# A change to a kernel

A Trainium2 kernel in Tile. Each change is traced through the code before it is run; then its result is given, and at the end why.

## The inputs

From the reference program:

~~~python
D_MODEL = 1024
BATCH = 1
SEQ = 2048
DEPTH = 1
MIX_W = D_MODEL
POOL_W = MIX_W // 2
POOL_GROUPS = 4
POOL_GC = POOL_W // POOL_GROUPS
POOL_WINDOWS = (2, 4, 8, 16)
RWKV_C = MIX_W - POOL_W
HEAD_N = 64
N_HEAD = RWKV_C // HEAD_N
DECAY_LORA = 64
ICLR_LORA = 64
GATE_LORA = 128
SHIFT_COLS = 3 * RWKV_C + DECAY_LORA + ICLR_LORA + GATE_LORA
IN_COLS = POOL_W + SHIFT_COLS
D_FF = ((8 * D_MODEL // 3 + 255) // 256) * 256
RMS_EPS = 1e-6
GN_EPS = 64e-5
kernel_name = "hybrid_pool_rwkv7_adaln_block"
_drawn_inputs = setup_inputs
def setup_inputs(seed: int = 0) -> dict:
    key = jax.random.key(seed)
    ks = iter(jax.random.split(key, 32))
    f32 = jnp.float32
    nrm = lambda shape, s: jax.random.normal(next(ks), shape, f32) * s
    uni = lambda shape, lo, hi: jax.random.uniform(next(ks), shape, f32, lo, hi)
    L, D, C = DEPTH, D_MODEL, RWKV_C
    return {
        "x": nrm((BATCH, SEQ, D), 1.0),
        "c": nrm((BATCH, D), 1.0),
        "ada_w": nrm((L, D, 6 * D), D ** -0.5),
        "ada_b": nrm((L, 6 * D), 0.02),
        "norm1_g": 1.0 + nrm((L, D), 0.02),
        "w_in": nrm((L, D, IN_COLS), D ** -0.5),
        "mu_shift": uni((L, SHIFT_COLS), 0.05, 0.95),
        "pool_w": nrm((L, POOL_GROUPS, POOL_GC, POOL_GC), POOL_GC ** -0.5),
        "pool_scale": 1.0 + nrm((L, POOL_W), 0.1),
        "w0": uni((L, C), -6.0, -1.0),
        "w_decay_up": nrm((L, DECAY_LORA, C), 0.5 * DECAY_LORA ** -0.5),
        "a0": nrm((L, C), 0.1),
        "w_iclr_up": nrm((L, ICLR_LORA, C), 0.5 * ICLR_LORA ** -0.5),
        "w_gate_up": nrm((L, GATE_LORA, C), GATE_LORA ** -0.5),
        "k_k": 0.85 + nrm((L, C), 0.02),
        "k_a": 1.0 + nrm((L, C), 0.02),
        "r_k": nrm((L, C), 0.1),
        "lnx_w": 1.0 + nrm((L, C), 0.02),
        "lnx_b": nrm((L, C), 0.02),
        "w_out": nrm((L, MIX_W, D), MIX_W ** -0.5),
        "norm2_g": 1.0 + nrm((L, D), 0.02),
        "w_ffn_gu": nrm((L, D, 2 * D_FF), D ** -0.5),
        "w_ffn_down": nrm((L, D_FF, D), D_FF ** -0.5),
        "final_g": 1.0 + nrm((D,), 0.02),
    }
def setup_inputs(seed=0):
    import zlib
    import numpy as np
    out = dict(_drawn_inputs(seed))
    spreads = {}
    factors = {'norm1_g': 4.846,
     'w_decay_up': 10.176,
     'a0': 5.698,
     'k_a': 3.525,
     'lnx_w': 200.0,
     'lnx_b': 200.0,
     'norm2_g': 20.513,
     'final_g': 24.374,
     'pool_scale': 6.029,
     'k_k': 64.0}
    for name, (base, spread) in spreads.items():
        noise = np.random.default_rng([zlib.crc32(name.encode()), seed]).standard_normal(out[name].shape)
        drawn = base * np.exp(spread * noise) if base else spread * noise
        out[name] = __import__('jax').numpy.asarray(drawn.astype(out[name].dtype))
    for name, factor in factors.items():
        out[name] = (out[name] * factor).astype(out[name].dtype)
    return out
~~~

## The kernel

This version passes the check below.

~~~python
import math
import concourse.bass as bass
import concourse.tile as tile
from concourse import mybir
F32 = mybir.dt.float32
F32R = mybir.dt.float32r
AF = mybir.ActivationFunctionType
ALU = mybir.AluOpType
PSUM = bass.MemoryType.PSUM
DRAM = bass.MemoryType.DRAM
D = 1024
T = 2048
KT = D // 128
TB = 512
NB = T // TB
CH = 64
NC = TB // CH
FT = 22
NZ = 18
WINS = (2, 4, 8, 16)
DEC = -0.5 * math.exp(-0.5)
COLS = {}
_o = 0
for _n, _w in (
    ("c", 8), ("n1", 8), ("n2", 8), ("fg", 8), ("ab", 48), ("mu", 14), ("ps", 4), ("w0", 4), ("a0", 4),
    ("kk", 4), ("ka", 4), ("rk", 4), ("lw", 4), ("lb", 4),
):
    COLS[_n] = (_o, _w)
    _o += _w
NCOLS = _o
CONSTS = {}
_o = 0
for _n, _w in (("id", 128), ("gm", 128), ("sm", 512), ("ic", 64)):
    CONSTS[_n] = (_o, _w)
    _o += _w
NCONST = _o
OUT_PLAN = (
    ((0, 0, 512), (0, 512, 1024)),
    ((1, 0, 512), (0, 1024, 1536)),
    ((1, 512, 1024),),
    ((1, 1024, 1536), (0, 1536, 2048)),
    ((1, 1536, 1792), (1, 1792, 2048)),
)
OUT_ORDER = [o for step in OUT_PLAN for o in step]
def build(tc, io):
    nc = tc.nc
    V, S, G, P, Q = nc.vector, nc.scalar, nc.gpsimd, nc.tensor, nc.sync
    dram = tc.alloc_tile_pool(name="dram", bufs=1, space=DRAM)
    keep = tc.alloc_tile_pool(name="keep", bufs=1)
    wp = tc.alloc_tile_pool(name="wp", bufs=1)
    col = keep.tile([128, NCOLS], F32, name="col")
    Q.dma_start(col, io["cols"])
    cst = keep.tile([128, NCONST], F32, name="cst")
    Q.dma_start(cst, io["consts"])
    def C(n):
        o, w = CONSTS[n]
        return cst[:, o : o + w]
    def K(n, i=None):
        o, w = COLS[n]
        return col[:, o : o + w] if i is None else col[:, o + i : o + i + 1]
    ident = C("id")
    one1 = keep.tile([128, 1], F32, name="one1")
    G.memset(one1, 1.0)
    sums = keep.tile([128, 3, 128], F32R, name="sums")
    raw = wp.tile([128, 8, 128], F32, tag="wraw", bufs=3, name="sums0")
    Q.dma_start(raw[:, 0:2, :], io["sums"])
    S.copy(sums[:, 0:2, :], raw[:, 0:2, :])
    S.activation(sums[:, 2, :], ident, AF.Identity, bias=1.0, scale=0.0)
    bd, cmat, ones = (sums[:, i, :] for i in range(3))
    dAR = [dram.tile([NC, 128, 4, 128], F32, name=f"dAR{b}") for b in range(NB)]
    dBH = [dram.tile([NC, 128, 4, 128], F32, name=f"dBH{b}") for b in range(NB)]
    dGM = [dram.tile([NC, 128, 4, 2, 128], F32, name=f"dGM{b}") for b in range(NB)]
    dN = [dram.tile([128, 32, 32], F32, name=f"dN{b}") for b in range(NB)]
    dV = dram.tile([128, 4, 64 + T], F32, name="dV")
    dBV = [dram.tile([128, 4, TB], F32, name=f"dBV{b}") for b in range(NB)]
    dG = [dram.tile([128, 4, TB], F32, name=f"dG{b}") for b in range(NB)]
    dPM = [dram.tile([128, 4, TB], F32, name=f"dPM{b}") for b in range(NB)]
    dX2 = [dram.tile([128, KT, TB], F32, name=f"dX2{b}") for b in range(NB)]
    pcs = keep.tile([128, NB * NC, 4], F32, name="pcs")
    def wload(src, n=8):
        raw = wp.tile([128, 8, 128], F32, tag="wraw", bufs=3, name="wraw")
        Q.dma_start(raw[:, :n, :], src)
        return raw
    def wsplit(raw, n=8):
        hi = wp.tile([128, 8, 128], F32R, tag="whi", bufs=2, name="whi")
        lo = wp.tile([128, 8, 128], F32R, tag="wlo", bufs=2, name="wlo")
        S.copy(hi[:, :n, :], raw[:, :n, :])
        V.tensor_tensor(lo[:, :n, :], raw[:, :n, :], hi[:, :n, :].bitcast(F32), op=ALU.subtract)
        return hi, lo
    def weights():
        srcs = []
        for b in range(NB):
            pool, rwkv = [0, 1, 2, 3], [16, 17] + [q + ct for ct in range(4) for q in (8, 4, 12)]
            srcs += [(io["w_in"][ct], 8) for ct in (pool + rwkv if b + 1 < NB else rwkv + pool)]
        for part, lo, hi in OUT_ORDER:
            srcs += [(io["w_out"][m][:, 4 * part : 4 * part + 4, :], 4) for m in range(KT)]
        for _ in range(NB):
            srcs += [(io["w_gu"][half * FT + f], 8) for f in range(FT) for half in range(2)]
            for m in range(KT):
                srcs += [(io["w_dn"][m][:, f : min(f + 8, FT), :], min(8, FT - f)) for f in range(0, FT, 8)]
        ahead = None
        for src, n in srcs:
            cur, ahead = ahead, wsplit(wload(src, n), n)
            if cur:
                yield cur
        yield ahead
    stream = weights()
    def mm3(ps, w, x, start, stop):
        P.matmul(ps, w[0], x[0], start=start, stop=False)
        P.matmul(ps, w[0], x[1], start=False, stop=False)
        P.matmul(ps, w[1], x[0], start=False, stop=stop)
    def mm2(ps, w, x):
        P.matmul(ps, w, x[0], start=True, stop=False)
        P.matmul(ps, w, x[1], start=False, stop=True)
    def parts(pool, tag, src, bufs, n=TB, eng=None):
        hi = pool.tile([128, n], F32R, tag=tag, name="hi", bufs=bufs)
        lo = pool.tile([128, n], F32R, tag=tag, name="lo", bufs=bufs)
        S.copy(hi, src)
        (eng or V).tensor_tensor(lo, src, hi.bitcast(F32), op=ALU.subtract)
        return hi, lo
    eps = keep.tile([128, 2], F32, name="eps")
    G.memset(eps[:, 0:1], 1e-6)
    G.memset(eps[:, 1:2], 64e-5)
    cact = keep.tile([128, 8], F32, name="cact")
    th8 = keep.tile([128, 8], F32, name="th8")
    S.activation(th8, K("c"), AF.Tanh, scale=0.5)
    V.scalar_tensor_tensor(th8, th8, 1.0, K("c"), op0=ALU.add, op1=ALU.mult)
    V.tensor_scalar(cact, th8, 0.5, None, op0=ALU.mult)
    omm = keep.tile([128, 14], F32, name="omm")
    V.tensor_scalar(omm, K("mu"), -1.0, 1.0, op0=ALU.mult, op1=ALU.add)
    halves = keep.tile([128, 16], F32, name="halves")
    w0h, a0h, kah, kao = (halves[:, 4 * i : 4 * i + 4] for i in range(4))
    V.tensor_scalar(w0h, K("w0"), 0.5, None, op0=ALU.mult)
    V.tensor_scalar(a0h, K("a0"), 0.5, None, op0=ALU.mult)
    V.tensor_scalar(kah, K("ka"), 0.5, None, op0=ALU.mult)
    V.tensor_scalar(kao, K("ka"), -0.5, 1.0, op0=ALU.mult, op1=ALU.add)
    mod = keep.tile([128, 48], F32, name="mod")
    gs = keep.tile([128, 16], F32, name="gs")
    G1, G2 = gs[:, 0:8], gs[:, 8:16]
    def ada_steps(acc, psum, ptag, pbufs, j, tile_of):
        for k in range(KT):
            w = tile_of(k)
            if k == 0:
                V.tensor_scalar(acc, w, cact[:, k : k + 1], None, op0=ALU.mult)
            else:
                V.scalar_tensor_tensor(acc, w, cact[:, k : k + 1], acc, op0=ALU.mult, op1=ALU.add)
            yield
        ps = psum.tile([128, TB], F32, tag=ptag, name="ada", bufs=pbufs)
        for m in range(8):
            P.matmul(ps[:, m : m + 1], acc[:, m * 128 : m * 128 + 128], one1, start=True, stop=True)
        V.tensor_tensor(mod[:, 8 * j : 8 * j + 8], ps[:, 0:8], K("ab")[:, 8 * j : 8 * j + 8], op=ALU.add)
    def rms_scale(pool, psum, ptag, pbufs, xs):
        acc = pool.tile([128, TB], F32, tag="acc", name="acc", bufs=1)
        for k in range(KT):
            if k == 0:
                S.square(acc, xs[k])
            else:
                sq = pool.tile([128, TB], F32, tag="nt", name="sq", bufs=2)
                S.square(sq, xs[k])
                G.tensor_tensor(acc, acc, sq, op=ALU.add)
        ps = psum.tile([128, TB], F32, tag=ptag, name="ms", bufs=pbufs)
        mm2(ps, ones, parts(pool, "hl2", acc, 2))
        rs = pool.tile([128, TB], F32, tag="rs", name="rs", bufs=1)
        S.activation(rs, ps, AF.Ln, bias=eps[:, 0:1], scale=1.0 / D)
        S.activation(rs, rs, AF.Exp, scale=-0.5)
        return rs
    def norm(xs, rs, gain):
        for k in range(KT):
            V.scalar_tensor_tensor(xs[k], xs[k], gain[:, k : k + 1], rs, op0=ALU.mult, op1=ALU.mult)
    def split(xs, shift, hh, hl):
        for k in range(KT):
            sh = shift[:, k : k + 1]
            S.activation(hh[:, k, :], xs[k], AF.Identity, bias=sh)
            V.scalar_tensor_tensor(hl[:, k, :], xs[k], sh, hh[:, k, :].bitcast(F32), op0=ALU.add, op1=ALU.subtract)
    def invert(pool, N):
        W = pool.tile([128, 32, 32], F32, name="W", bufs=1)
        G.memset(W, 0.0)
        G.memset(W.rearrange("p a b -> p (a b)")[:, 0:1024:33], 1.0)
        for t in range(31, 0, -1):
            n = 32 - t
            tmp = pool.tile([128, 256], F32, tag="itmp", name="itmp", bufs=2)
            tv = tmp[:, : t * n].rearrange("p (s c) -> p s c", c=n)
            V.tensor_tensor(
                tv,
                N[:, t, 0:t].unsqueeze(2).to_broadcast([128, t, n]),
                W[:, t, t:32].unsqueeze(1).to_broadcast([128, t, n]),
                op=ALU.mult,
            )
            V.tensor_tensor(W[:, 0:t, t:32], W[:, 0:t, t:32], tv, op=ALU.add)
        return W
    p0 = tc.alloc_tile_pool(name="p0", bufs=1, reuse_waits="tile")
    ps0 = tc.alloc_tile_pool(name="ps0", bufs=1, space=PSUM)
    def load_x(b):
        xs = []
        for k in range(KT):
            xt = p0.tile([128, TB], F32, tag="xt", name="xt", bufs=8)
            Q.dma_start(xt, io["xT"][k, :, b * TB : (b + 1) * TB])
            xs.append(xt)
        return xs
    def ada_first(j, tags):
        acc = p0.tile([128, 1024], F32, tag="W", name="aacc", bufs=1)
        big = []
        for i, tag in enumerate(tags):
            t = p0.tile([128, 4, 1024], F32, tag=tag, name="adaw")
            for k in range(4):
                Q.dma_start(t[:, k, :], io["ada"][j, 4 * i + k].rearrange("p a b -> p (a b)"))
            big.append(t)
        return ada_steps(acc, ps0, "lo", 2, j, lambda k: big[k // 4][:, k % 4, :])
    first = ada_first(1, ("hh", "hl"))
    xs = load_x(0)
    for _ in first:
        pass
    V.scalar_tensor_tensor(G1, mod[:, 8:16], 1.0, K("n1"), op0=ALU.add, op1=ALU.mult)
    first = ada_first(0, ("gm", "hh"))
    rs = rms_scale(p0, ps0, "lo", 2, xs)
    norm(xs, rs, G1)
    for _ in first:
        pass
    def ada_rest():
        for j in (2, 3, 4, 5):
            acc = p0.tile([128, 1024], F32, tag="W", name="aacc", bufs=1)
            yield from ada_steps(acc, ps0, "lo", 2, j, lambda k: wload(io["ada"][j, k]).rearrange("p a b -> p (a b)"))
        V.scalar_tensor_tensor(G2, mod[:, 32:40], 1.0, K("n2"), op0=ALU.add, op1=ALU.mult)
    rest = ada_rest()
    zv = p0.tile([128, 4, 64], F32, tag="tmp", name="zv", bufs=5)
    G.memset(zv, 0.0)
    Q.dma_start(dV[:, :, 0:64], zv)
    lw = wload(io["lora"]).rearrange("p a b -> p (a b)")
    lwh, lwl = parts(p0, "lw", lw, 2, n=1024)
    pw = p0.tile([128, 4, 128], F32, tag="tmp", name="pw", bufs=5)
    Q.dma_start(pw, io["poolw"])
    pwh, pwl = parts(p0, "pw", pw.rearrange("p a b -> p (a b)"), 2)
    carry = [p0.tile([128, 16], F32, name=f"carry{i}") for i in range(2)]
    halo = [p0.tile([128, 4, 16], F32, name=f"halo{i}") for i in range(2)]
    G.memset(carry[0], 0.0)
    G.memset(halo[0], 0.0)
    gmask = C("gm").unsqueeze(1).to_broadcast([128, 4, 128])
    for b in range(NB):
        hh = p0.tile([128, KT, TB], F32R, name="hh")
        hl = p0.tile([128, KT, TB], F32R, name="hl")
        split(xs, mod[:, 0:8], hh, hl)
        def project(ct):
            w = next(stream)
            ps = ps0.tile([128, TB], F32, tag="mm", name="z", bufs=4)
            for k in range(KT):
                mm3(ps, (w[0][:, k, :], w[1][:, k, :]), (hh[:, k, :], hl[:, k, :]), k == 0, k == KT - 1)
            if b >= 2:
                next(rest, None)
            return ps
        def tmp_tile(name):
            return p0.tile([128, TB], F32, tag="tmp", name=name, bufs=5)
        def small_psum(name):
            return ps0.tile([128, TB], F32, tag="lo", name=name, bufs=2)
        def shifted(ct, tag, bufs=1):
            j = ct - 4
            ps = project(ct)
            t1 = tmp_tile("t1")
            S.activation(t1, ps, AF.Copy, scale=omm[:, j : j + 1])
            z = p0.tile([128, TB], F32, tag=tag, name=tag, bufs=bufs)
            prev, new = carry[b % 2], carry[(b + 1) % 2]
            V.scalar_tensor_tensor(z[:, 1:TB], ps[:, 0 : TB - 1], K("mu", j), t1[:, 1:TB], op0=ALU.mult, op1=ALU.add)
            V.scalar_tensor_tensor(z[:, 0:1], prev[:, j : j + 1], K("mu", j), t1[:, 0:1], op0=ALU.mult, op1=ALU.add)
            V.tensor_copy(new[:, j : j + 1], ps[:, TB - 1 : TB])
            return z
        ds = []
        def pool_out(g):
            pm = small_psum("pm")
            c0 = slice(g * 128, g * 128 + 128)
            mm3(pm, (pwh[:, c0], pwl[:, c0]), ds[g], True, True)
            yp = tmp_tile("yp")
            S.activation(yp, pm, AF.Copy, scale=K("ps", g))
            Q.dma_start(dPM[b][:, g, :], yp)
        def pool_mixer():
            for g in range(4):
                w = WINS[g]
                ps = project(g)
                ub = p0.tile([128, 16 + TB], F32, name="ub", bufs=2)
                G.tensor_copy(ub[:, 0:16], halo[b % 2][:, g, :])
                S.copy(ub[:, 16:], ps)
                G.tensor_copy(halo[(b + 1) % 2][:, g, :], ub[:, TB : TB + 16])
                cur = ub
                s = 1
                while s < w:
                    nxt = p0.tile([128, 16 + TB], F32, tag="ua", name="ua", bufs=2)
                    lo = 2 * s - 1
                    G.tensor_tensor(nxt[:, lo:], cur[:, lo:], cur[:, lo - s : 16 + TB - s], op=ALU.add)
                    cur, s = nxt, 2 * s
                d = tmp_tile("d")
                V.scalar_tensor_tensor(d, cur[:, 16:], 1.0 / w, ub[:, 16:], op0=ALU.mult, op1=ALU.subtract)
                if b == 0:
                    ic = C("ic")[:, 16 * g : 16 * g + 16]
                    V.tensor_tensor(d[:, 0:16], cur[:, 16:32], ic, op=ALU.mult)
                    V.tensor_tensor(d[:, 0:16], d[:, 0:16], ub[:, 16:32], op=ALU.subtract)
                if g:
                    pool_out(g - 1)
                ds.append(parts(p0, "dp", d, 4))
            pool_out(3)
        if b + 1 < NB:
            pool_mixer()
        xwa = shifted(16, "zv_", 2)
        xg = shifted(17, "zr", 2)
        S.activation(xwa[0:64, :], xwa[0:64, :], AF.Tanh)
        lah, lal = parts(p0, "la", xwa, 2)
        S.activation(xg, xg, AF.Tanh, scale=0.5)
        V.tensor_scalar(xg, xg, 0.5, 0.5, op0=ALU.mult, op1=ALU.add)
        lgh, lgl = parts(p0, "lg", xg, 2)
        if b + 1 < NB:
            xs = load_x(b + 1)
            rs = rms_scale(p0, ps0, "lo", 2, xs)
            norm(xs, rs, G1)
        N = p0.tile([128, 32, 32], F32, name="N")
        for ct in range(4):
            zk = shifted(8 + ct, "zk", 2)
            zr = shifted(4 + ct, "zr", 2)
            zvv = shifted(12 + ct, "zv_", 2)
            Q.dma_start(dV[:, ct, 64 + b * TB : 64 + (b + 1) * TB], zvv)
            c0 = slice(ct * 128, ct * 128 + 128)
            c1 = slice(512 + ct * 128, 512 + ct * 128 + 128)
            pd = small_psum("pd")
            mm3(pd, (lwh[0:64, c0], lwl[0:64, c0]), (lah[0:64, :], lal[0:64, :]), True, True)
            thd = p0.tile([128, TB], F32, tag="tm2", name="thd", bufs=4)
            S.activation(thd, pd, AF.Tanh, bias=w0h[:, ct : ct + 1], scale=0.5)
            pa = small_psum("pa")
            mm3(pa, (lwh[64:128, c0], lwl[64:128, c0]), (lah[64:128, :], lal[64:128, :]), True, True)
            tha = p0.tile([128, TB], F32, tag="tm2", name="tha", bufs=4)
            S.activation(tha, pa, AF.Tanh, bias=a0h[:, ct : ct + 1], scale=0.5)
            pg = small_psum("pg")
            mm3(pg, (lwh[:, c1], lwl[:, c1]), (lgh, lgl), True, True)
            gt = tmp_tile("gt")
            S.copy(gt, pg)
            Q.dma_start(dG[b][:, ct, :], gt)
            sq = tmp_tile("sqk")
            S.activation(sq, zk, AF.Square, scale=K("kk", ct))
            pn = small_psum("pn")
            mm2(pn, bd, parts(p0, "hl2", sq, 2, eng=G))
            rn = p0.tile([128, TB], F32, tag="tm2", name="rn", bufs=4)
            V.tensor_scalar(rn, pn, 1e-24, None, op0=ALU.max)
            S.activation(rn, rn, AF.Ln)
            S.activation(rn, rn, AF.Exp, scale=-0.5)
            G.tensor_scalar(thd, thd, 1.0, None, op0=ALU.add)
            cum = p0.tile([128, TB], F32, tag="tm2", name="cum", bufs=4)
            V.tensor_tensor_scan(cum, C("sm"), thd, 0.0, op0=ALU.mult, op1=ALU.add)
            cum3 = cum.rearrange("p (c t) -> p c t", t=CH)
            pp = p0.tile([128, NC, CH + 1], F32, name="pp")
            G.memset(pp[:, :, 0:1], 1.0)
            S.activation(pp[:, :, 1 : CH + 1], cum3, AF.Exp, scale=DEC)
            pi = p0.tile([128, NC, CH], F32, name="pi")
            S.activation(pi, cum3, AF.Exp, scale=-DEC)
            G.tensor_copy(pcs[:, b * NC : (b + 1) * NC, ct : ct + 1], pp[:, :, CH : CH + 1])
            kn = p0.tile([128, TB], F32, name="kn")
            V.scalar_tensor_tensor(kn, zk, K("kk", ct), rn, op0=ALU.mult, op1=ALU.mult)
            kn3 = kn.rearrange("p (c t) -> p c t", t=CH)
            ar = p0.tile([128, NC, 2, CH], F32, tag="ar", name="ar")
            bk = p0.tile([128, NC, 2, CH], F32, tag="bk", name="bk")
            V.scalar_tensor_tensor(ar[:, :, 0, :], kn3, -1.0, pp[:, :, 0:CH], op0=ALU.mult, op1=ALU.mult)
            V.tensor_tensor(ar[:, :, 1, :], zr.rearrange("p (c t) -> p c t", t=CH), pp[:, :, 1 : CH + 1], op=ALU.mult)
            ar2 = ar.rearrange("p c a t -> p c (a t)")
            Q.dma_start(dAR[b][:, :, ct, :].rearrange("c p t -> p c t"), ar2)
            q = p0.tile([128, TB], F32, name="q")
            S.activation(q, tha, AF.Identity, bias=kao[:, ct : ct + 1], scale=kah[:, ct : ct + 1])
            V.tensor_tensor(q, q, zk, op=ALU.mult)
            V.scalar_tensor_tensor(kn, tha, 1.0, kn, op0=ALU.add, op1=ALU.mult)
            V.scalar_tensor_tensor(bk[:, :, 0, :], kn3, 0.5, pi, op0=ALU.mult, op1=ALU.mult)
            V.tensor_tensor(bk[:, :, 1, :], q.rearrange("p (c t) -> p c t", t=CH), pi, op=ALU.mult)
            bk2 = bk.rearrange("p c a t -> p c (a t)")
            bh = p0.tile([128, NC, 128], F32, name="bh")
            G.tensor_tensor(bh, bk2, pp[:, :, CH : CH + 1].to_broadcast([128, NC, 128]), op=ALU.mult)
            Q.dma_start(dBH[b][:, :, ct, :].rearrange("c p t -> p c t"), bh)
            V.scalar_tensor_tensor(q, zr, K("rk", ct), q, op0=ALU.mult, op1=ALU.mult)
            pb = small_psum("pb")
            mm2(pb, bd, parts(p0, "hl2", q, 2, eng=G))
            bv = tmp_tile("bv")
            V.tensor_tensor(bv, pb, zvv, op=ALU.mult)
            Q.dma_start(dBV[b][:, ct, :], bv)
            if ct % 2 == 0:
                gm = p0.tile([128, 2, NC, 2, 128], F32, name="gm")
            for hf in range(2):
                for par in range(2):
                    ps = ps0.tile([128, 4, 128], F32, tag="gr", name="gr", bufs=2)
                    r = slice(64 * par, 64 * par + 64)
                    for c in range(4):
                        P.matmul(ps[:, c, :], bk2[r, 4 * hf + c, :], ar2[r, 4 * hf + c, :], start=True, stop=True)
                    V.tensor_tensor(gm[:, ct % 2, 4 * hf : 4 * hf + 4, par, :], ps, gmask, op=ALU.mult)
            Q.dma_start(
                dGM[b][:, :, ct].rearrange("c p a t -> p c (a t)"), gm[:, ct % 2].rearrange("p c a t -> p c (a t)")
            )
            if ct % 2 == 1:
                g5 = gm.rearrange("p x c a t -> p (x c a) t")
                for bi in range(2):
                    q0 = 64 * bi + 32 * (ct // 2)
                    r = slice(32 * bi, 32 * bi + 32)
                    V.transpose(N[q0 : q0 + 32, :, :], g5[r, :, r].rearrange("p u t -> p t u"))
        if b + 1 == NB:
            pool_mixer()
        if b == 0:
            Q.dma_start(dN[0], invert(p0, N))
        else:
            Q.dma_start(dN[b], N)
    for _ in rest:
        pass
    ps0.release()
    p0.release()
    p1 = tc.alloc_tile_pool(name="p1", bufs=2, reuse_waits="tile")
    ps1 = tc.alloc_tile_pool(name="ps1", bufs=1, space=PSUM, reuse_waits="tile")
    Sb = [p1.tile([128, 4, 128], F32, name=f"Sb{i}", bufs=1) for i in range(2)]
    G.memset(Sb[0], 0.0)
    G.memset(Sb[1], 0.0)
    MT = [p1.tile([64, 4, NC, 2, 64], F32, name=f"MT{i}", bufs=1) for i in range(2)]
    for m in MT:
        G.memset(m[32:64].rearrange("p a c h t -> p (a c h) t")[:, :, 0:32], 0.0)
    def diagonals(b):
        N = p1.tile([128, 32, 32], F32, name="N1", bufs=1)
        Q.dma_start(N, dN[b])
        W = invert(p1, N) if b else N
        mt = MT[b % 2]
        mu = mt.rearrange("p a c h t -> p (a c h) t")
        m11 = p1.tile([32, 4, NC, 2, 32], F32, name="m11", bufs=1)
        mm = m11.rearrange("p a c h t -> p (a c h) t")
        for g in range(2):
            us = slice(32 * g, 32 * g + 32)
            for bi in range(2):
                q0 = 64 * bi + 32 * g
                r = slice(32 * bi, 32 * bi + 32)
                V.transpose(mu[r, us, r].rearrange("p u c -> p c u"), W[q0 : q0 + 32].rearrange("p s c -> p c s"))
            V.transpose(mm[:, us, :].rearrange("p u j -> p j u"), W[32 * g : 32 * g + 32])
        return mt, m11
    def chunk(b, c, mt, m11, yh, yl):
        cc = b * NC + c
        sb, sn = Sb[cc % 2], Sb[(cc + 1) % 2]
        g = p1.tile([128, 8, 128], F32, tag="cg", name="cg", bufs=3)
        Q.dma_start(g, dGM[b][c].rearrange("p x a t -> p (x a) t"))
        a = p1.tile([128, 4, 128], F32, tag="car", name="car")
        Q.dma_start(a, dAR[b][c])
        bh = p1.tile([128, 4, 128], F32, tag="cbh", name="cbh")
        Q.dma_start(bh, dBH[b][c])
        v = p1.tile([128, 4, 128], F32, tag="cv", name="cv")
        Q.dma_start(v, dV[:, :, cc * CH : cc * CH + 128])
        qs = p1.tile([64, 8, 32], F32, tag="qs", name="qs")
        ps = ps1.tile([128, 8, 32], F32, tag="gr", name="pq", bufs=1)
        for h in range(8):
            P.matmul(ps[32:64, h, :], g[0:32, h, 32:64], m11[:, h // 2, c, h % 2, :], start=True, stop=True)
        S.copy(qs[32:64], ps[32:64])
        ps = ps1.tile([128, 8, 32], F32, tag="gr", name="pq2", bufs=1)
        for h in range(8):
            P.matmul(ps[0:32, h, :], qs[32:64, h, :], mt[32:64, h // 2, c, h % 2, 32:64], start=True, stop=True)
        S.copy(mt[0:32, :, c, :, 32:64], ps[0:32].rearrange("p (a h) t -> p a h t", h=2))
        uv = p1.tile([128, 8, 64], F32, tag="uv", name="uv")
        ps = ps1.tile([128, 4, 128], F32, tag="tr", name="trv")
        for pr in range(4):
            P.transpose(ps[:, pr, :], v[:, pr, :], ident)
        S.copy(uv[64:128].rearrange("p h i -> p (h i)"), ps[64:128].rearrange("p a b -> p (a b)"))
        bt = p1.tile([128, 8, 64], F32, tag="bt", name="bt")
        ps = ps1.tile([128, 4, 128], F32, tag="tr", name="trb")
        for pr in range(4):
            P.transpose(ps[:, pr, :], bh[:, pr, :], ident)
        S.copy(bt.rearrange("p h i -> p (h i)"), ps.rearrange("p a b -> p (a b)"))
        pss = p1.tile([128, 4, 64], F32, tag="pss", name="pss")
        for par in range(2):
            r = slice(64 * par, 64 * par + 64)
            G.tensor_tensor(pss[r], sb[r, :, r], pcs[r, cc, :].unsqueeze(2).to_broadcast([64, 4, 64]), op=ALU.mult)
        px = ps1.tile([64, 8, 64], F32, tag="px", name="px")
        for h in range(8):
            P.matmul(px[:, h, :], g[64:128, h, 0:64], uv[64:128, h, :], start=h == 0, stop=False, skip_group_check=True)
        for pr in range(4):
            P.matmul(
                px[:, 2 * pr : 2 * pr + 2, :].rearrange("p h i -> p (h i)"), a[:, pr, 0:64], sb[:, pr, :],
                start=False, stop=pr == 3, skip_group_check=True,
            )
        xx = p1.tile([64, 8, 64], F32, tag="xx", name="xx")
        S.copy(xx, px)
        pu = ps1.tile([128, 8, 64], F32, tag="us", name="pu")
        for h in range(8):
            P.matmul(pu[0:64, h, :], mt[:, h // 2, c, h % 2, :], xx[:, h, :], start=True, stop=True)
        V.tensor_copy(uv[0:64], pu[0:64])
        pn = ps1.tile([128, 4, 64], F32, tag="us", name="pn")
        for h in range(8):
            r = slice(64 * (h % 2), 64 * (h % 2) + 64)
            P.matmul(pn[r, h // 2, :], bt[:, h, :], uv[:, h, :], start=True, stop=True)
        for par in range(2):
            r = slice(64 * par, 64 * par + 64)
            V.tensor_tensor(sn[r, :, r], pn[r], pss[r], op=ALU.add)
        py = ps1.tile([128, 4, 64], F32, tag="py", name="py")
        for pr in range(4):
            P.matmul(py[:, pr, :], sb[:, pr, :], a[:, pr, 64:128], start=pr == 0, stop=False, skip_group_check=True)
        for h in range(8):
            r = slice(64 * (h % 2), 64 * (h % 2) + 64)
            P.matmul(py[r, h // 2, :], uv[:, h, :], g[:, h, 64:128], start=False, stop=h >= 6, skip_group_check=True)
        t = slice(c % 4 * CH, c % 4 * CH + CH)
        S.copy(yh[:, :, t], py)
        V.tensor_tensor(yl[:, :, t], py, yh[:, :, t].bitcast(F32), op=ALU.subtract)
    HB = TB // 2
    HB = TB // 2
    def into(hi, lo, t):
        S.copy(hi, t)
        V.tensor_tensor(lo, t, hi.bitcast(F32), op=ALU.subtract)
    def mixer_norm(b, hf, yh, yl, mh, ml):
        cols = slice(hf * HB, hf * HB + HB)
        def t1(name):
            return p1.tile([128, HB], F32, tag="t1", name=name, bufs=8)
        for ct in range(4):
            bv = t1("bv1")
            Q.dma_start(bv, dBV[b][:, ct, cols])
            gg = t1("gg")
            Q.dma_start(gg, dG[b][:, ct, cols])
            pc = ps1.tile([128, HB], F32, tag="gn", name="pc", bufs=1)
            mm2(pc, cmat, (yh[:, ct, :], yl[:, ct, :]))
            ce = t1("ce")
            S.copy(ce, pc)
            sq = t1("sq1")
            S.square(sq, pc)
            pv = ps1.tile([128, HB], F32, tag="gn", name="pv", bufs=1)
            mm2(pv, bd, parts(p1, "hl2", sq, 4, n=HB))
            S.activation(sq, pv, AF.Ln, bias=eps[:, 1:2], scale=1.0 / 64)
            S.activation(sq, sq, AF.Exp, scale=-0.5)
            V.tensor_tensor(ce, ce, sq, op=ALU.mult)
            V.tensor_scalar(ce, ce, K("lw", ct), K("lb", ct), op0=ALU.mult, op1=ALU.add)
            V.tensor_tensor(ce, ce, bv, op=ALU.add)
            V.tensor_tensor(ce, ce, gg, op=ALU.mult)
            into(mh[:, ct, cols], ml[:, ct, cols], ce)
    rwkv_part = {}
    def out_proj(part, lo, hi):
        b, lo, hi = lo // TB, lo % TB, (hi - 1) % TB + 1
        if part:
            mh, ml = rwkv_part[b]
        else:
            mh = p1.tile([128, 4, TB], F32R, tag="mph", name="mph", bufs=1)
            ml = p1.tile([128, 4, TB], F32R, tag="mpl", name="mpl", bufs=1)
            for g in range(4):
                t = p1.tile([128, TB], F32, tag="xr", name="pm", bufs=4)
                Q.dma_start(t, dPM[b][:, g, :])
                into(mh[:, g, :], ml[:, g, :], t)
        for m in range(KT):
            w = next(stream)
            xr = p1.tile([128, TB], F32, tag="xr", name="xr", bufs=4)
            Q.dma_start(xr[:, lo:hi], dX2[b][:, m, lo:hi] if part else io["xT"][m, :, b * TB + lo : b * TB + hi])
            ps = ps1.tile([128, TB], F32, tag="mm", name="po", bufs=2)
            for k in range(4):
                mm3(ps[:, lo:hi], (w[0][:, k, :], w[1][:, k, :]), (mh[:, k, lo:hi], ml[:, k, lo:hi]), k == 0, k == 3)
            V.scalar_tensor_tensor(
                xr[:, lo:hi], ps[:, lo:hi], mod[:, 16 + m : 17 + m], xr[:, lo:hi], op0=ALU.mult, op1=ALU.add
            )
            Q.dma_start(dX2[b][:, m, lo:hi], xr[:, lo:hi])
    nxt = diagonals(0)
    for b in range(NB):
        inv = nxt
        for hf in range(2):
            yh = p1.tile([128, 4, HB], F32R, tag="yh", name="yh", bufs=3)
            yl = p1.tile([128, 4, HB], F32R, tag="yl", name="yl", bufs=3)
            for c in range(4 * hf, 4 * hf + 4):
                chunk(b, c, *inv, yh, yl)
            if hf == 0:
                mh = p1.tile([128, 4, TB], F32R, tag="mh", name="mh", bufs=1)
                ml = p1.tile([128, 4, TB], F32R, tag="ml", name="ml", bufs=1)
                rwkv_part[b] = mh, ml
                if b:
                    out_proj(*OUT_PLAN[b][0])
            mixer_norm(b, hf, yh, yl, mh, ml)
        if b + 1 < NB:
            nxt = diagonals(b + 1)
        for o in OUT_PLAN[b][1 if b else 0 :]:
            out_proj(*o)
    for o in OUT_PLAN[NB]:
        out_proj(*o)
    ps1.release()
    p1.release()
    p2 = tc.alloc_tile_pool(name="p2", bufs=2, reuse_waits="tile")
    ps2 = tc.alloc_tile_pool(name="ps2", bufs=1, space=PSUM, reuse_waits="tile")
    def load_x2(b):
        xs = []
        for k in range(KT):
            t = p2.tile([128, TB], F32, tag="x2t", name="x2t", bufs=8)
            Q.dma_start(t, dX2[b][:, k, :])
            xs.append(t)
        rs = rms_scale(p2, ps2, "ms", 2, xs)
        norm(xs, rs, G2)
        return xs
    xs = load_x2(0)
    for b in range(NB):
        h2h = p2.tile([128, KT, TB], F32R, tag="h2h", name="h2h", bufs=1)
        h2l = p2.tile([128, KT, TB], F32R, tag="h2l", name="h2l", bufs=1)
        split(xs, mod[:, 24:32], h2h, h2l)
        ah = p2.tile([128, FT, TB], F32R, tag="ah", name="ah", bufs=1)
        al = p2.tile([128, FT, TB], F32R, tag="al", name="al", bufs=1)
        for f in range(FT):
            pp = []
            for half in range(2):
                w = next(stream)
                ps = ps2.tile([128, TB], F32, tag="gu", name="gu", bufs=4)
                for k in range(KT):
                    mm3(ps, (w[0][:, k, :], w[1][:, k, :]), (h2h[:, k, :], h2l[:, k, :]), k == 0, k == KT - 1)
                pp.append(ps)
            th = p2.tile([128, TB], F32, tag="th", name="th")
            S.activation(th, pp[0], AF.Tanh, scale=0.5)
            V.scalar_tensor_tensor(th, th, 1.0, pp[0], op0=ALU.add, op1=ALU.mult)
            V.scalar_tensor_tensor(th, th, 0.5, pp[1], op0=ALU.mult, op1=ALU.mult)
            S.copy(ah[:, f, :], th)
            V.tensor_tensor(al[:, f, :], th, ah[:, f, :].bitcast(F32), op=ALU.subtract)
        if b + 1 < NB:
            xs = load_x2(b + 1)
        x3 = []
        for m in range(KT):
            ps = ps2.tile([128, TB], F32, tag="dn", name="dn", bufs=2)
            for f0 in range(0, FT, 8):
                n = min(8, FT - f0)
                w = next(stream)
                for i in range(n):
                    f = f0 + i
                    mm3(ps, (w[0][:, i, :], w[1][:, i, :]), (ah[:, f, :], al[:, f, :]), f == 0, f == FT - 1)
            xr = p2.tile([128, TB], F32, tag="xr2", name="xr2")
            Q.dma_start(xr, dX2[b][:, m, :])
            o = p2.tile([128, TB], F32, tag="x3", name="x3", bufs=8)
            V.scalar_tensor_tensor(o, ps, mod[:, 40 + m : 41 + m], xr, op0=ALU.mult, op1=ALU.add)
            x3.append(o)
        rs = rms_scale(p2, ps2, "ms", 2, x3)
        for m in range(KT):
            S.activation(x3[m], x3[m], AF.Copy, scale=K("fg", m))
            (G if m % 3 == 2 else V).tensor_tensor(x3[m], x3[m], rs, op=ALU.mult)
            Q.dma_start(io["outT"][m, :, b * TB : (b + 1) * TB], x3[m])
    ps2.release()
    p2.release()
    wp.release()
    keep.release()
    dram.release()
def layouts(i):
    import numpy as np
    f = np.float32
    def cols(a, n):
        return np.asarray(a, f).reshape(n, 128).T
    w_in = np.asarray(i["w_in"], f)[0].reshape(KT, 128, NZ, 128).transpose(2, 1, 0, 3)
    w_gu = np.asarray(i["w_ffn_gu"], f)[0].reshape(KT, 128, 2 * FT, 128).transpose(2, 1, 0, 3)
    w_out = np.asarray(i["w_out"], f)[0].reshape(KT, 128, KT, 128).transpose(2, 1, 0, 3)
    w_dn = np.asarray(i["w_ffn_down"], f)[0].reshape(FT, 128, KT, 128).transpose(2, 1, 0, 3)
    ada = np.asarray(i["ada_w"], f)[0].reshape(KT, 128, 6, 8, 128).transpose(2, 0, 1, 3, 4)
    lora = np.concatenate(
        [
            np.concatenate([np.asarray(i["w_decay_up"], f)[0], np.asarray(i["w_iclr_up"], f)[0]], axis=0),
            np.asarray(i["w_gate_up"], f)[0],
        ],
        axis=1,
    )
    parts = [
        ("c", i["c"]), ("n1", i["norm1_g"]), ("n2", i["norm2_g"]), ("fg", i["final_g"]), ("ab", i["ada_b"]),
        ("mu", i["mu_shift"]), ("ps", i["pool_scale"]), ("w0", i["w0"]), ("a0", i["a0"]), ("kk", i["k_k"]),
        ("ka", i["k_a"]), ("rk", i["r_k"]), ("lw", i["lnx_w"]), ("lb", i["lnx_b"]),
    ]
    allcols = np.concatenate([cols(a, COLS[n][1]) for n, a in parts], axis=1)
    s = np.arange(128)
    t = np.arange(128)
    same = (s[:, None] // 64) == (t[None, :] // 64)
    eye = np.eye(128, dtype=f)
    blk = same.astype(f)
    ss, tt = s[:, None] % 64, t[None, :] % 64
    gmask = np.where(t[None, :] < 64, ss < tt, ss <= tt).astype(f)
    smask = np.broadcast_to((np.arange(TB) % CH != 0).astype(f), (128, TB))
    inv = np.concatenate([1.0 / np.minimum(np.arange(16) + 1, w) for w in WINS]).astype(f)
    consts = np.concatenate(
        [eye, gmask, smask, np.broadcast_to(inv, (128, 64))], axis=1
    )
    return {
        "xT": np.asarray(i["x"], f)[0].T.reshape(KT, 128, T),
        "ada": ada, "cols": allcols, "consts": consts, "sums": np.stack([blk, eye - blk / f(64)], axis=1),
         "w_in": w_in, "w_out": w_out, "w_gu": w_gu, "w_dn": w_dn,
        "lora": lora.reshape(128, 8, 128), "poolw": np.asarray(i["pool_w"], f)[0].transpose(1, 0, 2),
    }
def kernel(**inputs):
    import numpy as np
    import concourse.bacc as bacc
    from concourse.bass_utils import run_bass_kernel_spmd
    arrays = {k: np.ascontiguousarray(v, dtype=np.float32) for k, v in layouts(inputs).items()}
    nc = bacc.Bacc("TRN2", target_bir_lowering=False, num_devices=1)
    io = {k: nc.dram_tensor(k, a.shape, F32, kind="ExternalInput").ap() for k, a in arrays.items()}
    io["outT"] = nc.dram_tensor("outT", (KT, 128, T), F32, kind="ExternalOutput").ap()
    with tile.TileContext(nc, schedule_with_timeline_sim=True) as tc:
        build(tc, io)
    r = run_bass_kernel_spmd(nc, [arrays], core_ids=[0])
    return np.ascontiguousarray(np.asarray(r.results[0]["outT"]).reshape(D, T).T).reshape(1, T, D)
~~~

## The check

Each version is built for the chip and then run in the instruction-level simulator with its race detector on. The run must end, and the outputs must be finite and agree with the reference within bounds. A version can fail by a data race, a semaphore race, a deadlock, NaN or inf, wrong values, a read of memory that it has not written, or a refusal by the build. The simulator fills memory that was never written with NaN and refuses most reads of bytes that still belong to an earlier tile. Tile gives a tile its slot at its first write; tiles of one tag take their slots in the order in which the code first writes them, while other ready work may be reordered; a deadlock over slots is found when the kernel is built.

## Change 1, to the kernel above

~~~diff
--- before.py
+++ after.py
@@ -189,7 +189,10 @@
             V.tensor_tensor(W[:, 0:t, t:32], W[:, 0:t, t:32], tv, op=ALU.add)
         return W
     p0 = tc.alloc_tile_pool(name="p0", bufs=1, reuse_waits="tile")
+    r0 = tc.alloc_tile_pool(name="r0", bufs=1, side="right", reuse_waits="tile")
     ps0 = tc.alloc_tile_pool(name="ps0", bufs=1, space=PSUM)
+    psr = tc.alloc_tile_pool(name="psr", bufs=1, side="right", space=PSUM)
+    turn = [0]
     def load_x(b):
         xs = []
         for k in range(KT):
@@ -201,7 +204,7 @@
         acc = p0.tile([128, 1024], F32, tag="W", name="aacc", bufs=1)
         big = []
         for i, tag in enumerate(tags):
-            t = p0.tile([128, 4, 1024], F32, tag=tag, name="adaw")
+            t = (p0 if tag == "gm" else r0).tile([128, 4, 1024], F32, tag=tag, name="adaw")
             for k in range(4):
                 Q.dma_start(t[:, k, :], io["ada"][j, 4 * i + k].rearrange("p a b -> p (a b)"))
             big.append(t)
@@ -222,33 +225,35 @@
             yield from ada_steps(acc, ps0, "lo", 2, j, lambda k: wload(io["ada"][j, k]).rearrange("p a b -> p (a b)"))
         V.scalar_tensor_tensor(G2, mod[:, 32:40], 1.0, K("n2"), op0=ALU.add, op1=ALU.mult)
     rest = ada_rest()
-    zv = p0.tile([128, 4, 64], F32, tag="tmp", name="zv", bufs=5)
+    zv = p0.tile([128, 4, 64], F32, tag="tmp", name="zv", bufs=4)
     G.memset(zv, 0.0)
     Q.dma_start(dV[:, :, 0:64], zv)
     lw = wload(io["lora"]).rearrange("p a b -> p (a b)")
     lwh, lwl = parts(p0, "lw", lw, 2, n=1024)
-    pw = p0.tile([128, 4, 128], F32, tag="tmp", name="pw", bufs=5)
+    pw = r0.tile([128, 4, 128], F32, tag="d", name="pw", bufs=3)
     Q.dma_start(pw, io["poolw"])
-    pwh, pwl = parts(p0, "pw", pw.rearrange("p a b -> p (a b)"), 2)
+    pwh, pwl = parts(r0, "pw", pw.rearrange("p a b -> p (a b)"), 2)
     carry = [p0.tile([128, 16], F32, name=f"carry{i}") for i in range(2)]
-    halo = [p0.tile([128, 4, 16], F32, name=f"halo{i}") for i in range(2)]
+    halo = [r0.tile([128, 4, 16], F32, name=f"halo{i}") for i in range(2)]
     G.memset(carry[0], 0.0)
     G.memset(halo[0], 0.0)
     gmask = C("gm").unsqueeze(1).to_broadcast([128, 4, 128])
     for b in range(NB):
-        hh = p0.tile([128, KT, TB], F32R, name="hh")
-        hl = p0.tile([128, KT, TB], F32R, name="hl")
+        hh = r0.tile([128, KT, TB], F32R, name="hh")
+        hl = r0.tile([128, KT, TB], F32R, name="hl")
         split(xs, mod[:, 0:8], hh, hl)
         def project(ct):
             w = next(stream)
-            ps = ps0.tile([128, TB], F32, tag="mm", name="z", bufs=4)
+            turn[0] += 1
+            pool, tag = (psr, "mm") if ct < 4 or turn[0] % 2 else (ps0, "z")
+            ps = pool.tile([128, TB], F32, tag=tag, name="z", bufs=2)
             for k in range(KT):
                 mm3(ps, (w[0][:, k, :], w[1][:, k, :]), (hh[:, k, :], hl[:, k, :]), k == 0, k == KT - 1)
             if b >= 2:
                 next(rest, None)
             return ps
         def tmp_tile(name):
-            return p0.tile([128, TB], F32, tag="tmp", name=name, bufs=5)
+            return p0.tile([128, TB], F32, tag="tmp", name=name, bufs=4)
         def small_psum(name):
             return ps0.tile([128, TB], F32, tag="lo", name=name, bufs=2)
         def shifted(ct, tag, bufs=1):
@@ -264,28 +269,28 @@
             return z
         ds = []
         def pool_out(g):
-            pm = small_psum("pm")
+            pm = psr.tile([128, TB], F32, tag="mm", name="pm", bufs=2)
             c0 = slice(g * 128, g * 128 + 128)
             mm3(pm, (pwh[:, c0], pwl[:, c0]), ds[g], True, True)
-            yp = tmp_tile("yp")
+            yp = r0.tile([128, TB], F32, tag="d", name="yp", bufs=3)
             S.activation(yp, pm, AF.Copy, scale=K("ps", g))
             Q.dma_start(dPM[b][:, g, :], yp)
         def pool_mixer():
             for g in range(4):
                 w = WINS[g]
                 ps = project(g)
-                ub = p0.tile([128, 16 + TB], F32, name="ub", bufs=2)
+                ub = r0.tile([128, 16 + TB], F32, name="ub", bufs=2)
                 G.tensor_copy(ub[:, 0:16], halo[b % 2][:, g, :])
                 S.copy(ub[:, 16:], ps)
                 G.tensor_copy(halo[(b + 1) % 2][:, g, :], ub[:, TB : TB + 16])
                 cur = ub
                 s = 1
                 while s < w:
-                    nxt = p0.tile([128, 16 + TB], F32, tag="ua", name="ua", bufs=2)
+                    nxt = r0.tile([128, 16 + TB], F32, tag="ua", name="ua", bufs=2)
                     lo = 2 * s - 1
                     G.tensor_tensor(nxt[:, lo:], cur[:, lo:], cur[:, lo - s : 16 + TB - s], op=ALU.add)
                     cur, s = nxt, 2 * s
-                d = tmp_tile("d")
+                d = r0.tile([128, TB], F32, tag="d", name="d", bufs=3)
                 V.scalar_tensor_tensor(d, cur[:, 16:], 1.0 / w, ub[:, 16:], op0=ALU.mult, op1=ALU.subtract)
                 if b == 0:
                     ic = C("ic")[:, 16 * g : 16 * g + 16]
@@ -293,10 +298,12 @@
                     V.tensor_tensor(d[:, 0:16], d[:, 0:16], ub[:, 16:32], op=ALU.subtract)
                 if g:
                     pool_out(g - 1)
-                ds.append(parts(p0, "dp", d, 4))
+                ds.append(parts(r0, "dp", d, 4))
             pool_out(3)
         if b + 1 < NB:
             pool_mixer()
+        else:
+            last_pool_mixer = pool_mixer
         xwa = shifted(16, "zv_", 2)
         xg = shifted(17, "zr", 2)
         S.activation(xwa[0:64, :], xwa[0:64, :], AF.Tanh)
@@ -390,8 +397,6 @@
                     q0 = 64 * bi + 32 * (ct // 2)
                     r = slice(32 * bi, 32 * bi + 32)
                     V.transpose(N[q0 : q0 + 32, :, :], g5[r, :, r].rearrange("p u t -> p t u"))
-        if b + 1 == NB:
-            pool_mixer()
         if b == 0:
             Q.dma_start(dN[0], invert(p0, N))
         else:
@@ -402,6 +407,7 @@
     p0.release()
     p1 = tc.alloc_tile_pool(name="p1", bufs=2, reuse_waits="tile")
     ps1 = tc.alloc_tile_pool(name="ps1", bufs=1, space=PSUM, reuse_waits="tile")
+    box = {}
     Sb = [p1.tile([128, 4, 128], F32, name=f"Sb{i}", bufs=1) for i in range(2)]
     G.memset(Sb[0], 0.0)
     G.memset(Sb[1], 0.0)
@@ -496,7 +502,7 @@
     def mixer_norm(b, hf, yh, yl, mh, ml):
         cols = slice(hf * HB, hf * HB + HB)
         def t1(name):
-            return p1.tile([128, HB], F32, tag="t1", name=name, bufs=8)
+            return box["q"].tile([128, HB], F32, tag="t1", name=name, bufs=8)
         for ct in range(4):
             bv = t1("bv1")
             Q.dma_start(bv, dBV[b][:, ct, cols])
@@ -509,7 +515,7 @@
             sq = t1("sq1")
             S.square(sq, pc)
             pv = ps1.tile([128, HB], F32, tag="gn", name="pv", bufs=1)
-            mm2(pv, bd, parts(p1, "hl2", sq, 4, n=HB))
+            mm2(pv, bd, parts(box["q"], "hl2", sq, 4, n=HB))
             S.activation(sq, pv, AF.Ln, bias=eps[:, 1:2], scale=1.0 / 64)
             S.activation(sq, sq, AF.Exp, scale=-0.5)
             V.tensor_tensor(ce, ce, sq, op=ALU.mult)
@@ -523,17 +529,17 @@
         if part:
             mh, ml = rwkv_part[b]
         else:
-            mh = p1.tile([128, 4, TB], F32R, tag="mph", name="mph", bufs=1)
-            ml = p1.tile([128, 4, TB], F32R, tag="mpl", name="mpl", bufs=1)
+            mh = box["q"].tile([128, 4, TB], F32R, tag="mph", name="mph", bufs=1)
+            ml = box["q"].tile([128, 4, TB], F32R, tag="mpl", name="mpl", bufs=1)
             for g in range(4):
-                t = p1.tile([128, TB], F32, tag="xr", name="pm", bufs=4)
+                t = box["q"].tile([128, TB], F32, tag="xr", name="pm", bufs=4)
                 Q.dma_start(t, dPM[b][:, g, :])
                 into(mh[:, g, :], ml[:, g, :], t)
         for m in range(KT):
             w = next(stream)
-            xr = p1.tile([128, TB], F32, tag="xr", name="xr", bufs=4)
+            xr = box["q"].tile([128, TB], F32, tag="xr", name="xr", bufs=4)
             Q.dma_start(xr[:, lo:hi], dX2[b][:, m, lo:hi] if part else io["xT"][m, :, b * TB + lo : b * TB + hi])
-            ps = ps1.tile([128, TB], F32, tag="mm", name="po", bufs=2)
+            ps = psr.tile([128, TB], F32, tag="mm", name="po", bufs=2)
             for k in range(4):
                 mm3(ps[:, lo:hi], (w[0][:, k, :], w[1][:, k, :]), (mh[:, k, lo:hi], ml[:, k, lo:hi]), k == 0, k == 3)
             V.scalar_tensor_tensor(
@@ -544,23 +550,25 @@
     for b in range(NB):
         inv = nxt
         for hf in range(2):
-            yh = p1.tile([128, 4, HB], F32R, tag="yh", name="yh", bufs=3)
-            yl = p1.tile([128, 4, HB], F32R, tag="yl", name="yl", bufs=3)
+            yh = p1.tile([128, 4, HB], F32R, tag="yh", name="yh")
+            yl = p1.tile([128, 4, HB], F32R, tag="yl", name="yl")
             for c in range(4 * hf, 4 * hf + 4):
                 chunk(b, c, *inv, yh, yl)
+            if b == 0 and hf == 0:
+                last_pool_mixer()
+                r0.release()
+                r1 = box["q"] = tc.alloc_tile_pool(name="r1", bufs=1, side="right", reuse_waits="tile")
             if hf == 0:
-                mh = p1.tile([128, 4, TB], F32R, tag="mh", name="mh", bufs=1)
-                ml = p1.tile([128, 4, TB], F32R, tag="ml", name="ml", bufs=1)
+                mh = r1.tile([128, 4, TB], F32R, tag="mh", name="mh", bufs=1)
+                ml = r1.tile([128, 4, TB], F32R, tag="ml", name="ml", bufs=1)
                 rwkv_part[b] = mh, ml
                 if b:
                     out_proj(*OUT_PLAN[b][0])
             mixer_norm(b, hf, yh, yl, mh, ml)
         if b + 1 < NB:
             nxt = diagonals(b + 1)
-        for o in OUT_PLAN[b][1 if b else 0 :]:
-            out_proj(*o)
-    for o in OUT_PLAN[NB]:
-        out_proj(*o)
+            for o in OUT_PLAN[b][1 if b else 0 :]:
+                out_proj(*o)
     ps1.release()
     p1.release()
     p2 = tc.alloc_tile_pool(name="p2", bufs=2, reuse_waits="tile")
@@ -575,12 +583,16 @@
         norm(xs, rs, G2)
         return xs
     xs = load_x2(0)
+    for o in OUT_PLAN[NB - 1][1:] + OUT_PLAN[NB]:
+        out_proj(*o)
+    r1.release()
+    r2 = tc.alloc_tile_pool(name="r2", bufs=1, side="right", reuse_waits="tile")
     for b in range(NB):
         h2h = p2.tile([128, KT, TB], F32R, tag="h2h", name="h2h", bufs=1)
         h2l = p2.tile([128, KT, TB], F32R, tag="h2l", name="h2l", bufs=1)
         split(xs, mod[:, 24:32], h2h, h2l)
-        ah = p2.tile([128, FT, TB], F32R, tag="ah", name="ah", bufs=1)
-        al = p2.tile([128, FT, TB], F32R, tag="al", name="al", bufs=1)
+        ah = r2.tile([128, FT, TB], F32R, tag="ah", name="ah", bufs=1)
+        al = r2.tile([128, FT, TB], F32R, tag="al", name="al", bufs=1)
         for f in range(FT):
             pp = []
             for half in range(2):
@@ -589,7 +601,7 @@
                 for k in range(KT):
                     mm3(ps, (w[0][:, k, :], w[1][:, k, :]), (h2h[:, k, :], h2l[:, k, :]), k == 0, k == KT - 1)
                 pp.append(ps)
-            th = p2.tile([128, TB], F32, tag="th", name="th")
+            th = r2.tile([128, TB], F32, tag="th", name="th", bufs=2)
             S.activation(th, pp[0], AF.Tanh, scale=0.5)
             V.scalar_tensor_tensor(th, th, 1.0, pp[0], op0=ALU.add, op1=ALU.mult)
             V.scalar_tensor_tensor(th, th, 0.5, pp[1], op0=ALU.mult, op1=ALU.mult)
@@ -599,16 +611,16 @@
             xs = load_x2(b + 1)
         x3 = []
         for m in range(KT):
-            ps = ps2.tile([128, TB], F32, tag="dn", name="dn", bufs=2)
+            ps = psr.tile([128, TB], F32, tag="mm", name="dn", bufs=2)
             for f0 in range(0, FT, 8):
                 n = min(8, FT - f0)
                 w = next(stream)
                 for i in range(n):
                     f = f0 + i
                     mm3(ps, (w[0][:, i, :], w[1][:, i, :]), (ah[:, f, :], al[:, f, :]), f == 0, f == FT - 1)
-            xr = p2.tile([128, TB], F32, tag="xr2", name="xr2")
+            xr = r2.tile([128, TB], F32, tag="xr2", name="xr2", bufs=2)
             Q.dma_start(xr, dX2[b][:, m, :])
-            o = p2.tile([128, TB], F32, tag="x3", name="x3", bufs=8)
+            o = r2.tile([128, TB], F32, tag="x3", name="x3", bufs=8)
             V.scalar_tensor_tensor(o, ps, mod[:, 40 + m : 41 + m], xr, op0=ALU.mult, op1=ALU.add)
             x3.append(o)
         rs = rms_scale(p2, ps2, "ms", 2, x3)
@@ -617,6 +629,8 @@
             (G if m % 3 == 2 else V).tensor_tensor(x3[m], x3[m], rs, op=ALU.mult)
             Q.dma_start(io["outT"][m, :, b * TB : (b + 1) * TB], x3[m])
     ps2.release()
+    psr.release()
+    r2.release()
     p2.release()
     wp.release()
     keep.release()
~~~

### Trace

1. The hunks, in order.
 - New pools `r0` (SBUF, right side) and `psr` (PSUM, right side), plus the counter `turn`.
 - `adaw` for `hh`/`hl` comes from `r0`; `gm` stays in `p0`.
 - Tag `tmp` goes from 5 to 4 slots. `pw` goes to a new `r0` tag `d` with 3 slots. The `pw` parts, `halo`, `hh`, `hl`, `ub`, `ua` and `dp` move to `r0`.
 - `project` alternates `psr` `mm` and `ps0` `z`, 2 slots each. `pm` uses `psr`; `yp` and `d` use tag `d`.
 - The last block's `pool_mixer` is saved as `last_pool_mixer` and its old call removed.
 - In the second phase, `box["q"]` stands for `r1`, which takes `t1`, `hl2`, `mph`, `mpl`, `xr`, `mh` and `ml`. `yh`/`yl` drop from 3 to 2 slots, and the `out_proj` accumulator moves to `psr`.
 - After `chunk(0, 3)` come `last_pool_mixer()`, `r0.release()` and the allocation of `r1`.
 - The last `out_proj` calls move behind `load_x2(0)`, and `r2` takes the FFN tiles.

2. PSUM banks. First phase: `lo` 2, `z` 2, `gr` 2 and `psr` 2 make 8. Second: `gr`, `tr`, `px`, `us`, `py`, `gn` at one each make 6, plus 2. Third: `ms` 2, `gu` 4, plus 2. The Trainium skill's PSUM page gives 8 banks per partition, so each phase fits exactly.

3. Weight order. Block 3 in `weights()` is `rwkv + pool`, then `OUT_ORDER`. Before the deferred call, block 3 has consumed its 14 rwkv weights. `last_pool_mixer` takes the 4 pool weights, and the first `out_proj(0, 0, 512)` comes later in block 0. `OUT_PLAN[3][0]` is consumed in block 3, then `OUT_PLAN[3][1:] + OUT_PLAN[4]` before any `w_gu`. The order matches.

4. Does the deferred mixer touch a released pool? `project(g)` has `ct < 4`, so it picks `psr`; `ub`, `ua`, `d`, `dp` and `yp` use `r0`, and `pm` uses `psr`. None reaches `p0` or `ps0`. That part closes.

5. Which block does the deferred mixer name? `pool_mixer`, `pool_out` and `project` read `b` from `build`, and the later `for b in range(NB):` rebinds that same variable. At `if b == 0 and hf == 0: last_pool_mixer()` it is 0, while `hh`, `hl` and `ds` are those of block 3. So it reads `halo[0]` rather than `halo[1]`, takes the `if b == 0` branch with `ic`, and writes `Q.dma_start(dPM[b][:, g, :], yp)` into `dPM[0]`. Block 3 made no other call, so `dPM[3]` has no writer. Later `out_proj(0, 1536, 2048)` sets `b` to 3 and reads `dPM[3][:, g, :]`. If the build completes, this is a read of DRAM never written; block 0's pool data is also replaced.

6. Does the first phase fit in SBUF? `p0` and `r0` are both live with `keep` and `wp`. Bytes per partition for `keep`: `col` 126 floats padded to 512, `one1` 32, `cst` 3328, `sums` 1536, `pcs` 512, `eps` 32, `cact` 32, `th8` 32, `omm` 64, `halves` 64, `mod` 192, `gs` 64, making 6400. `wp`: 7 slots of 4096, making 28672. Together 35072.

7. `p0` after the change.
 - `xt` 16384, `W` 4096, `gm` 16384, `tmp` 8192, `lw` 8192, `carry` 128: 53376.
 - `zk`, `zr`, `zv_` 12288; `la` and `lg` 8192; `N` 4096; `tm2` 8192: 86144.
 - `pp` 2080, `pi` 2048, `kn` 2048, `ar` and `bk` 8192, `q` 2048, `bh` 4096: 106656.
 - `hl2` 4096, `acc` 2048, `nt` 4096, `rs` 2048, `itmp` 2048: 120992.

8. `r0`: `hh` and `hl` 32768, `d` 6144, `pw` 4096, `halo` 512, `ub` 4224, `ua` 4224, `dp` 8192, making 60160. The total is 35072 + 120992 + 60160 = 216224 bytes.

9. The limit. The Trainium skill's SBUF page gives 224 KiB active less 16 KiB of descriptor scratch, about 208 KiB or 212992 bytes. The new total is 3232 bytes above it. The version before had `tmp` at 10240 and no `d`, so 216224 - 6144 + 2048 = 212128, which is 864 below and agrees with its build. The net growth is 4096 bytes, since moving tiles from left to right saves nothing while both pools are live.

10. Could some tag be free in the first phase? `hh`/`hl` already share their bytes with `adaw` by tag, `aacc` shares `W` with the inverse, and both pools last until after the block loop. Nothing printed releases a tag early.

11. Later phases. `p1` is now about 110 KiB beside `r0` at 58.75, then `r1` at 52. `p2` at 60 with `r2` at 112 and 34.25 of base gives about 206.25 KiB, or 211200 bytes, under the limit. Only the first phase is over.

12. Weighing. The deferred mixer's late-bound `b` leaves `dPM[3]` unwritten on every schedule, but that shows only once the pools have been placed. The space excess comes earlier, at allocation. It rests on the scratch being the full 16 KiB; a slightly larger limit would leave the unwritten read as the first failure. The forecast is a refusal for lack of SBUF space, with the `dPM[3]` read next.

Verdict before the run: the build refuses it (chance of passing: 2 in 100).

### Result

The version was refused by the build.

~~~text
ValueError: Not enough space for pool "r0" with 58.75 kb per partition, max_allocated=0 in MemoryType.SB. There was 55.4375 kb per partition left
  Pool allocated at kernel.py:192
  line 688, in kernel: build(tc, io)
  line 636, in build: keep.release()
~~~

## Trying a fix

Steps 8 and 9 found this: the message's 58.75 kb is step 8's `r0`, and 55.4375 kb left makes it 3.3125 kb over. Halving `dp` supplies 4 kb, since `pool_out(g - 1)` precedes each refill. Step 5's late-bound `b` is mended by default arguments.

~~~diff
--- before.py
+++ after.py
@@ -269,5 +269,5 @@
             return z
         ds = []
-        def pool_out(g):
+        def pool_out(g, b=b):
             pm = psr.tile([128, TB], F32, tag="mm", name="pm", bufs=2)
             c0 = slice(g * 128, g * 128 + 128)
@@ -276,5 +276,5 @@
             S.activation(yp, pm, AF.Copy, scale=K("ps", g))
             Q.dma_start(dPM[b][:, g, :], yp)
-        def pool_mixer():
+        def pool_mixer(b=b):
             for g in range(4):
                 w = WINS[g]
@@ -299,5 +299,5 @@
                 if g:
                     pool_out(g - 1)
-                ds.append(parts(r0, "dp", d, 4))
+                ds.append(parts(r0, "dp", d, 2))
             pool_out(3)
         if b + 1 < NB:
~~~

`r0` falls to 54.75 kb, under the 55.4375 kb left. Two `dp` slots hold one pair; the matmuls of the previous pair stand earlier in the code, so program order remains a valid order and no slot cycle arises. The deferred mixer now uses `halo[1]` and fills `dPM[3]`. The tightest later phase is `p2` with `r2`, at 172 kb over the base, with about 1.6 kb spare. A pass is likely. Chance of passing: 87 in 100.

The patched version passed the check.

The run confirms that the patched version builds and meets the reference in the simulator; it was not run on a chip. The patch cures both faults: the pool shrinks by real bytes, and the deferred mixer keeps block 3. The `b=b` defaults and the `dp` count were not tested separately. It gives up room for two hi/lo pairs at once. Cutting `ub` to one slot and `d` to two would free 2112 + 2048 = 4160 bytes instead; that was not run.

## Why change 1 failed

The rule comes from the message: a pool must fit in the SBUF left beside the pools live with it. The kernel before the change had one large first-phase pool, with one more `tmp` slot and no tag `d`, and fitted. The second fault's rule is Python's: a closure reads the loop variable when it is called. Earlier, each call stood inside its own block. The build refuses the failing version, so nothing of it reaches a chip.

The trace in hindsight. Steps 6 to 9 decided it, and step 8's sum for `r0` holds.

Step 9's figure for the excess, 3232 bytes, is too small: the message gives 60160 - 56768 = 3392. The 160 bytes between are not explained by any printed line. Its "864 below" for the earlier kernel becomes 704 by the same measure.

The result settles step 12's doubt about the size of the limit. Step 5's late-bound `b` is real in the code, but no run showed it: the first build stopped before it, and the patched version had both faults mended at once.

To carry over. When a change moves tiles from one SBUF pool into a second pool that is live at the same time, add both pools up in bytes with every new tag and slot count, since the move itself frees nothing. When it also defers a closure past its loop, check which value of the loop variable the closure will read.
